# A change to a kernel

A Trainium2 kernel in raw Bass. Each change is traced through the code before it is run; then its result is given, and at the end why.

## The inputs

From the reference program:

~~~python
D_MODEL = 1024
BATCH = 1
SEQ = 512
DEPTH = 1
MIX_WIDTH = D_MODEL
HEAD_DIM = 64
ATT_WIDTH = MIX_WIDTH // 2
ATT_HEADS = ATT_WIDTH // HEAD_DIM
IDX_HEADS = 4
IDX_DIM = HEAD_DIM
TOPK_MAX = 256
Q_BLOCK = 128
ROPE_THETA = 10000.0
INDEXER_SCALE = (IDX_HEADS ** -0.5) * (IDX_DIM ** -0.5)
SSD_WIDTH = MIX_WIDTH - ATT_WIDTH
SSD_HEAD_DIM = 64
SSD_HEADS = SSD_WIDTH // SSD_HEAD_DIM
SSD_GROUPS = 2
D_STATE = 64
CONV_WIDTH = 4
CONV_CH = SSD_WIDTH + 2 * SSD_GROUPS * D_STATE
CHUNK = 128
N_GROUPS_MOE = 4
EXPERTS_PER_GROUP = 4
N_EXPERTS = N_GROUPS_MOE * EXPERTS_PER_GROUP
TOP_K_IN_GROUP = 2
EXPERT_FF = 256
ALPHA = (2 * DEPTH) ** 0.25
BETA = (8 * DEPTH) ** -0.25
LN_EPS = 1e-5
IN_SPLIT_SIZES = (ATT_WIDTH, HEAD_DIM, HEAD_DIM, IDX_HEADS * IDX_DIM, IDX_DIM, IDX_HEADS, SSD_WIDTH, CONV_CH, SSD_HEADS)
IN_WIDTH = sum(IN_SPLIT_SIZES)
IN_SPLIT_POINTS = tuple(int(v) for v in np.cumsum(IN_SPLIT_SIZES)[:-1])
DEPTH_2 = 2
MEM_LEN = 256
RNN_WIDTH = D_MODEL
def setup_inputs(seed=0):
    out = dict(first_inputs(seed))
    for name, value in second_inputs(seed + 1).items():
        if name != "x":
            out[name + "_2"] = value
    return out
def setup_inputs(seed=0):
    import zlib
    import numpy as np
    out = dict(_drawn_inputs(seed))
    spreads = {}
    factors = {'conv_b': 5.777,
     'b_route_group': 18.599,
     'b_route_expert': 8.0,
     'conv_b_2': 6.6,
     'b_rg_2': 200.0,
     'b_ig_2': 64.0,
     'sinks_2': 24.508}
    for name, (base, spread) in spreads.items():
        noise = np.random.default_rng([zlib.crc32(name.encode()), seed]).standard_normal(out[name].shape)
        drawn = base * np.exp(spread * noise) if base else spread * noise
        out[name] = jnp.asarray(drawn.astype(out[name].dtype))
    for name, factor in factors.items():
        out[name] = (out[name] * factor).astype(out[name].dtype)
    return out
~~~

## The kernel

This version passes the check below. Parts that the changes do not touch are left out, as marked.

~~~python
from contextlib import ExitStack
import numpy as np
import concourse.bass as bass
from concourse import mybir
ALU = mybir.AluOpType
ACT = mybir.ActivationFunctionType
F32 = mybir.dt.float32
F32R = mybir.dt.float32r
AX = mybir.AxisListType
P = 128
T = 512
NT = T // P
D = 1024
KD = D // P
HD = 64
# ... lines 16 to 24 left out
LAYERS, MEM = 2, 256
ALPHA2 = 4 ** 0.25
Q_HEADS2, KV_HEADS2, X_HEADS = 16, 2, 4
FF2 = 2816
XR0, GR0, QQ0, KK0, VV0, GRNN0, GATT0 = 0, 1024, 2048, 3072, 3200, 3328, 4352
SLAB, RING = 1024, 3
# ... lines 31 to 33 left out
FF_HALVES = ((0, 12), (12, 10))
L_BASE = N_FIRST + N_EXPERT * EXPERTS
SLABS = L_BASE + LAYERS * N_LAYER
CONSTS = [("ident", 128), ("rot1", 128), ("dup", 128), ("duprot", 128), ("rot2", 128), ("swap", 128),
# ... lines 38 to 50 stand in the diff
              "taps0", "convolved", "activated", "sp_in", "sp_exp", "sp_sum", "sp_log", "sp_done",
# ... lines 52 to 58 stand in the diff
    eye = np.eye(P, dtype=np.float32)
    c["ident"] = eye
    rot1, rot2, dup, swap = (np.zeros((P, P), np.float32) for _ in range(4))
# ... lines 62 to 88 left out
    turned = (np.arange(P) % HD < 16)[:, None]
# ... lines 90 to 92 left out
def build(nc, A, out):
    KB = 1024
    top = [(nc.sbuf_base + 63) // 64 * 64]
    def place(name, shape, dtype=F32, offset=None):
        size = 4 * int(np.prod(shape[1:]))
        if offset is None:
            offset, top[0] = top[0], (top[0] + size + 63) // 64 * 64
        else:
            offset = arena + offset * KB
        return nc.alloc_sbuf_tensor_at(name, shape, dtype, offset=offset)
    w_raw = place("w_raw", [P, RING, SLAB])
    w_hi = place("w_hi", [P, RING, SLAB], F32R)
    w_lo = place("w_lo", [P, RING, SLAB], F32R)
    res = place("res", [P, NT, D])
    x_hi = place("x_hi", [P, KD, T], F32R)
    x_lo = place("x_lo", [P, KD, T], F32R)
# ... lines 109 to 114 left out
    lam = place("lam", [P, 8, KD])
# ... lines 116 to 124 left out
    vbuf = place("vbuf", [P, 2, T])
# ... lines 126 to 140 left out
    consts = {}
    at = 0
    for name, width in CONSTS:
        consts[name] = const[:, at:at + width]
        at += width
    ident = consts["ident"]
    ps = nc.alloc_psum_tensor("ps", [P, 8, 512], F32)
# ... lines 148 to 173 left out
    qf = place("qf", [P, 8, T], F32, 0)
    kr = place("kr", [P, T], F32, 16)
    ks = place("ks", [P, 2, T], F32, 18)
    vr = place("vr", [P, T], F32, 22)
    vt2 = place("vt2", [P, NT, P], F32, 24)
    sc2 = place("sc2", [P, 2, 2, 256], F32, 26)
    pt2 = place("pt2", [P, 2, 2, 256], F32, 30)
    ot2 = place("ot2", [P, NT, D], F32, 34)
    oh2 = place("oh2", [P, KD, T], F32R, 50)
# ... lines 183 to 188 stand in the diff
    ga = place("ga", [P, KD, T], F32, 66)
    t8 = place("t8", [P, KD, T], F32, 34)
    t4 = place("t4", [P, 4, T], F32, 82)
# ... lines 192 to 194 left out
    mem_h = place("mem_h", [P, KD, MEM], F32R, 8)
    mem_l = place("mem_l", [P, KD, MEM], F32R, 16)
    kc = place("kc", [P, KD, MEM], F32, 24)
    vc = place("vc", [P, 2, D], F32, 32)
    qc = place("qc", [P, KD, T], F32, 40)
# ... lines 200 to 204 left out
    fh = place("fh", [P, 12, T], F32R, 0)
    fl = place("fl", [P, 12, T], F32R, 24)
    fsg = place("fsg", [P, 2, 2, T], F32, 48)
    fhd = place("fhd", [P, 2, T], F32, 56)
# ... lines 209 to 221 left out
    with ExitStack() as ctx:
# ... lines 223 to 229 left out
        hi_done, lo_done, slab_used = sem("hi_done"), sem("lo_done"), sem("slab_used")
# ... lines 231 to 243 left out
        def view(w):
            return w.rearrange("(k p) n -> p k n", p=P)
        def f_pair(v, c0, width=256):
            for h in range(2):
                yield v[:, 4 * h:4 * h + 4, c0:c0 + width]
        def rows(v, ks_, c0=0):
# ... lines 250 to 265 left out
        def expert_down(e):
            v = view(A["w_down"][0][e])
            for h in range(2):
# ... lines 269 to 275 stand in the diff
                yield from f_pair(view(A["w_br_attn_2"][l]), 256 * p)
# ... lines 277 to 284 left out
            for p in range(4):
                yield from f_pair(w, GRNN0 + 256 * p)
# ... lines 287 to 296 stand in the diff
                for p in range(n // 2):
                    yield from f_pair(wi, 128 * c0 + 256 * p)
# ... lines 299 to 301 left out
        def _(sync):
            slab = Count()
            def load(src):
                slot = slab.n % RING
# ... lines 306 to 335 left out
            def low(slot, value):
                pool.wait_ge(hi_done, value)
                pool.tensor_tensor(w_lo[:, slot, :], w_raw[:, slot, :], w_hi[:, slot, :].bitcast(F32),
                                   ALU.subtract).then_inc(lo_done, 1)
# ... lines 340 to 345 left out
        def _(pe):
            slab, phase = Count(), Count()
            used_later = [False]
            def mm(o, a, b, first=True, last=True, inc=None):
                ins = pe.matmul(o, a, b, start=first, stop=last)
                if inc is not None:
                    assert not used_later[0]
                    ins.then_inc(s[inc], 1)
                elif used_later[0]:
                    ins.then_inc(slab_used, 1)
                    used_later[0] = False
                return ins
            def flip(o, a, inc=None):
                n = a.shape[0]
                ins = pe.transpose(o, a, ident[:n, :n])
                if inc is not None:
                    assert not used_later[0]
                    ins.then_inc(s[inc], 1)
                elif used_later[0]:
                    ins.then_inc(slab_used, 1)
                    used_later[0] = False
            def flush():
                if used_later[0]:
                    pe.drain().then_inc(slab_used, 1)
                    used_later[0] = False
            def barrier():
                flush()
                pe.drain().then_inc(arrived, 1)
                pe.wait_ge(go[phase.n % 2], 1)
                pe.drain()
                phase.n += 1
            def take():
                pe.wait_ge(lo_done, slab.at(1))
                slab.n += 1
                return (slab.n - 1) % RING
            def three(o, ah, al, bh, bl, first, last, inc=None):
                mm(o, ah, bh, first, False)
                mm(o, al, bh, False, False)
                return mm(o, ah, bl, False, last, inc)
            def three_t(o, xh, xl, wh, wl, first, last, inc=None):
# ... lines 386 to 419 stand in the diff
                                inc if (t == NT - 1 and k == KD - 1) else None)
                used_later[0] = True
            def to_features(src, tiles=NT):
                for k in range(KD):
# ... lines 424 to 432 stand in the diff
                        flip(ps[:, k, t * P:t * P + P], res[:, t, k * P:k * P + P],
                             "transposed" if t == NT - 1 else None)
# ... lines 435 to 531 left out
            for c in range(NT):
# ... lines 533 to 549 left out
                for g in range(S_GROUPS):
                    pe.wait_ge(s["decayed"], 2 * c + g + 1)
                    for h in range(4):
                        q = (g * 4 + h) * HD
                        mm(ps[:, 4, q:q + HD], lm[:, g, h, :], xdt[:, c, q:q + HD],
                           inc="chunk_products" if (h == 3 and g == 1) else None)
            barrier()
            to_features(ot1)
# ... lines 558 to 565 stand in the diff
                pair_f((0, 1), x_hi, x_lo, inc="gates_full")
                if e is not None:
                    pe.wait_ge(s["hidden"], 2 * e + 2)
                pair_f((2, 3), x_hi, x_lo, inc="ups_full")
            def down(e):
                flush()
                pe.wait_ge(s["hidden_lo"], 2 * e + 2)
                for half in range(2):
                    slot = take()
                    for t in range(NT):
                        pe.wait_ge(s["downs_free"], 8 * e + (4 * half + t + 1))
                        tk = slice(t * P, t * P + P)
# ... lines 578 to 584 left out
            pe.sem_inc(s["downs_free"], 4)
# ... lines 586 to 589 left out
            slab.leave()
# ... lines 591 to 616 stand in the diff
                    lo, w = max(i - 1, 0) * P, width2(unit)
# ... lines 618 to 621 left out
                def values2(unit, h, j):
                    kv = HD * (unit[1] // 4)
# ... lines 624 to 641 stand in the diff
                barrier()
                for g in range(2):
                    for h in range(2):
                        slot = take()
                        for q in range(4):
# ... lines 647 to 650 left out
                            for kk in range(2):
                                k, col = 4 * h + 2 * blk + kk, (2 * blk + kk) * 256 + c * P
# ... lines 653 to 676 stand in the diff
                    for h in range(2):
# ... lines 678 to 686 left out
                to_features(ot3)
# ... lines 688 to 707 stand in the diff
        def _(act):
            slab, phase = Count(), Count()
            links = [0]
            def link(ins):
                links[0] += 1
                ins.then_inc(s["act_link"], 1)
                act.wait_ge(s["act_link"], links[0])
            def barrier():
                act.drain().then_inc(arrived, 1)
                act.wait_ge(go[phase.n % 2], 1)
# ... lines 718 to 728 stand in the diff
                    act.activation(w_hi[:, n % RING, :], w_raw[:, n % RING, :], ACT.Copy).then_inc(hi_done, 1)
                    slab.n += 1
            def load(*pairs):
                for dst, src in pairs:
                    act.dma_start(dst, src).then_inc(s["params_landed"], 16)
            def high_parts(hi, nt=T, affine=None):
# ... lines 735 to 773 left out
            def softplus(e, x, log, u):
                act.wait_ge(s["sp_in"], 1)
                act.activation(e, x, ACT.Exp, scale=-1.0).then_inc(s["sp_exp"], 1)
                act.wait_ge(s["sp_sum"], 1)
                act.activation(log, u, ACT.Ln).then_inc(s["sp_log"], 1)
            def per_feature(name, l):
                return A[name + "_f"][l]
            def load_norm(g, b, l):
                load((gain[:, 0, :], A[g][l].partition_broadcast(P)), (gain[:, 1, :], A[b][l].partition_broadcast(P)),
                     (gain_f[:, 0, :], per_feature(g, l)), (gain_f[:, 1, :], per_feature(b, l)))
# ... lines 784 to 787 left out
            def norm_high_parts():
                high_parts(x_hi, affine=lambda k: (gain_f[:, 0, k:k + 1], gain_f[:, 1, k:k + 1]))
# ... lines 790 to 866 left out
            high_parts(oh1, affine=lambda k: (1.0, 0.0) if k < 4 else (norm_w[:, k - 4:k - 3], 0.0))
# ... lines 868 to 879 stand in the diff
            act.wait_ge(s["gate_in"], 1)
# ... lines 881 to 899 left out
            barrier()
# ... lines 901 to 937 stand in the diff
                        act.wait_ge(s["products"], 4 * p + c + 1)
                        if p >= 1:
                            act.wait_ge(s["banks_read"], 2 * (p - 1) + c + 1)
                        act.activation(sgm[:, c, :], ps[:, b + c, :], ACT.Sigmoid).then_inc(s["evacuated"], 1)
# ... lines 942 to 968 left out
                for j in range(8):
# ... lines 970 to 972 left out
                    act.activation(vbuf[:, j % 2, :], ps[:, j, :], ACT.Sigmoid, bias=gate_bias[:, 1, j:j + 1])\
                       .then_inc(s["i_done"], 1)
                    if j % 4 == 3:
                        split(1)
# ... lines 977 to 999 stand in the diff
                    for j in (2 * p, 2 * p + 1):
                        act.wait_ge(s["chunk_ready"], j + 1)
                        act.activation(mh[:, j, :], mg[:, j, :], ACT.Copy).then_inc(s["hi_ready"], 1)
                    split(2)
# ... lines 1004 to 1016 stand in the diff
# ... lines 1017 to 1019 left out
                for t in range(2):
# ... lines 1021 to 1060 stand in the diff
        def _(dve):
            phase = Count()
            links = [0]
            def link(ins):
                links[0] += 1
                ins.then_inc(s["dve_link"], 1)
                dve.wait_ge(s["dve_link"], links[0])
            def barrier():
                dve.wait_ge(arrived, 2)
                dve.drain()
                dve.sem_clear(phase_range)
                dve.sem_clear(arrived)
                dve.sem_clear(go[1 - phase.n % 2])
                dve.drain().then_inc(go[phase.n % 2], 1)
                phase.n += 1
                links[0] = 0
            def low_parts(hi, lo, source, nt=T, count=KD):
                for k in range(count):
                    dve.wait_ge(s["hi_ready"], k + 1)
                    dve.tensor_tensor(lo[:, k, 0:nt], source(k), hi[:, k, 0:nt].bitcast(F32), ALU.subtract)\
                       .then_inc(s["lo_ready"], 1)
            def from_banks(nt=T):
                return lambda k: ps[:, k, 0:nt]
# ... lines 1084 to 1164 left out
            def residual_gain(scale=None):
                for t in range(NT):
                    ins = dve.tensor_tensor(res[:, t, :], res[:, t, :], gain[:, 0, :], ALU.mult)
                link(ins)
                for t in range(NT):
                    ins = dve.tensor_tensor(res[:, t, :], res[:, t, :], gain[:, 1, :], ALU.add)
                link(ins)
                if scale is not None:
                    link(dve.tensor_scalar(res[:, :, :], res[:, :, :], scale, None, ALU.mult))
# ... lines 1174 to 1179 left out
                dve.tensor_tensor(rl[:, 0, :], ps[:, j, :], sin, ALU.mult).then_inc(s["banks_read"], 1)
# ... lines 1181 to 1293 left out
            low_parts(oh1, ol1, from_vbuf)
# ... lines 1295 to 1301 stand in the diff
                                   route_b[:, :].unsqueeze(1).broadcast_to([P, NT, 20]), ALU.add))
# ... lines 1303 to 1342 left out
                    dve.tensor_tensor(ehd[:, c, :], esg[:, c, :], ps[:, 2 + c, :], ALU.mult).then_inc(s["hidden"], 1)
# ... lines 1344 to 1347 left out
            def expert_sum(e):
                for half in range(2):
                    for t in range(NT):
# ... lines 1351 to 1353 left out
                        dve.scalar_tensor_tensor(y, ps[:, 4 + t, :], gate, y, ALU.mult, ALU.add)\
                           .then_inc(s["downs_free"], 1)
# ... lines 1356 to 1358 left out
                expert_hidden(e + 1)
# ... lines 1360 to 1387 stand in the diff
                attention(UNITS2, width2, sc2, mask2, HD ** -0.5,
                          lambda unit: heads(ot2[:, unit[0], P * unit[1]:P * unit[1] + P], 2),
# ... lines 1390 to 1396 stand in the diff
                        dve.wait_ge(s["evacuated"], 2 * p + c + 1)
                        dve.wait_ge(s["products"], 4 * p + 2 + c + 1)
                        dve.tensor_tensor(mg[:, 2 * p + c, :], sgm[:, c, :], ps[:, b + 2 + c, :], ALU.mult)\
                           .then_inc(s["banks_read"], 1)
                barrier()
                for j in range(8):
                    dve.wait_ge(s["taps0"], j + 1)
                    for back in (1, 2, 3):
                        ins = dve.scalar_tensor_tensor(xc2[:, j, back:T], t4[:, j % 4, 0:T - back],
# ... lines 1406 to 1408 left out
                    ins.then_inc(s["convolved"], 1)
                low_parts(yh, yl, lambda k: xc2[:, k, :])
                barrier()
                for j in range(8):
                    dve.wait_ge(s["i_done"], j + 1)
                    dve.tensor_tensor(xc2[:, j, :], xc2[:, j, :], vbuf[:, j % 2, :], ALU.mult).then_inc(s["i_used"], 1)
# ... lines 1415 to 1439 stand in the diff
                    for c in range(2):
                        j = 2 * p + c
                        dve.wait_ge(s["evacuated"], j + 1)
# ... lines 1443 to 1445 left out
                        dve.wait_ge(s["banks_read"], j + 1)
                        dve.tensor_tensor(mg[:, j, :], mg[:, j, :], vbuf[:, c, :], ALU.add).then_inc(s["chunk_ready"], 1)
                    for j in (2 * p, 2 * p + 1):
                        dve.wait_ge(s["hi_ready"], j + 1)
                        dve.tensor_tensor(ml[:, j, :], mg[:, j, :], mh[:, j, :].bitcast(F32), ALU.subtract)
# ... lines 1451 to 1461 stand in the diff
                barrier()
                low_parts(oh3, ol3, from_banks())
# ... lines 1464 to 1505 stand in the diff
          "w_ig_2", "w_br_rnn_2", "w_br_attn_2", "sinks_2", "w_out_2", "ln1_g_2", "ln1_b_2",
# ... lines 1507 to 1529 left out
~~~

## The check

Each version is built for the chip and then run in the instruction-level simulator with its race detector on. The run must end, and the outputs must be finite and agree with the reference within bounds. A version can fail by a data race, a semaphore race, a deadlock, NaN or inf, wrong values, a read of memory that it has not written, or a refusal by the build. The simulator fills memory that was never written with NaN and refuses most reads of bytes that still belong to an earlier tile.

## Change 1, to the kernel above

~~~diff
--- before.py
+++ after.py
@@ -38,13 +38,13 @@
           ("tri", 128), ("cmask", 128), ("cmask_t", 128), ("swamask", 256), ("one", 128),
           ("cos1", T), ("sin1", T), ("cos2", T), ("sin2", T)]
 NCONST = sum(n for _, n in CONSTS)
-LAYER_BARRIERS = 20
+LAYER_BARRIERS = 12
 PHASE_SEMS = ("params_landed", "act_link", "dve_link",
               "products",
               "evacuated",
               "banks_read",
               "transposed", "hi_ready", "lo_ready", "chunk_ready",
-              "turned",
+              "small_products", "turned",
               "scores", "scores_read", "maxima", "probs", "sink_exp", "probs_t", "probs_t_copied", "values", "values_read",
               "summed", "variance", "deviation", "normalised",
               "relu", "relu_used", "dt_products",
@@ -52,7 +52,7 @@
               "cumulated", "decay_in", "decays", "tokens_x",
               "cb_products", "decay_masked", "decay_exp", "decayed", "chunk_products", "state_ready",
               "square_sum", "gate_in", "gate_exp",
-              "gates_full", "ups_full", "silu_done", "hidden", "hidden_hi", "hidden_lo", "downs_full", "downs_free",
+              "first_half_summed", "gates_full", "ups_full", "silu_done", "hidden", "hidden_hi", "hidden_lo", "downs_full", "downs_free",
               "r_done", "i_done", "i_used", "tanh_done", "decay_done", "mult2", "mult", "gelu_done")
 def tables():
     c = {}
@@ -183,6 +183,7 @@
     ol2 = place("ol2", [P, KD, T], F32R, 66)
     sgm = place("sgm", [P, 2, T], F32, 82)
     mg = place("mg", [P, KD, T], F32, 0)
+    gg = place("gg", [P, KD, T], F32, 50)
     xc2 = place("xc2", [P, KD, T], F32, 16)
     yh = place("yh", [P, KD, T], F32R, 34)
     yl = place("yl", [P, KD, T], F32R, 50)
@@ -269,7 +270,7 @@
                 yield v[:, :, 512 * h:512 * h + 512]
         def layer_slabs(l):
             w = view(A["w_in_2"][l])
-            for c0 in [*range(QQ0, KK0, 256), KK0]:
+            for c0 in [KK0, *range(QQ0, KK0, 256)]:
                 yield from f_pair(w, c0)
             for p in range(4):
                 yield from f_pair(w, GATT0 + 256 * p)
@@ -287,10 +288,10 @@
                 yield from f_pair(view(A["w_br_rnn_2"][l]), 256 * p)
             yield from rows(view(A["w_out_2"][l]), range(KD))
             for p in range(4):
+                yield from f_pair(view(A["cq_w_2"][l]), 256 * p)
+            for p in range(4):
                 yield from f_pair(view(A["ckv_w_2"][l]), 256 * p)
             yield from rows(view(A["ckv_w_2"][l]), range(KD), D)
-            for p in range(4):
-                yield from f_pair(view(A["cq_w_2"][l]), 256 * p)
             yield from rows(view(A["co_w_2"][l]), range(KD))
             wi, wo = view(A["ffn_wi_2"][l]), view(A["ffn_wo_2"][l])
             for c0, n in FF_HALVES:
@@ -386,34 +387,48 @@
                 mm(o, xh, wh, first, False)
                 mm(o, xh, wl, False, False)
                 return mm(o, xl, wh, False, last, inc)
-            def pair_f(banks, xh, xl, width=256, nt=T, inc="products"):
+            def pair_f(banks, xh, xl, width=256, nt=T, inc="products", follow=False):
                 for h in range(2):
                     slot = take()
                     for c, m in enumerate((P, width - P)):
                         for kk in range(4):
                             k, col, end = 4 * h + kk, kk * width + c * P, kk == 3
+                            if follow and c == 0:
+                                pe.wait_ge(s["lo_ready"], k + 1)
                             ins = three(ps[:m, banks[c], 0:nt], w_hi[:, slot, col:col + m], w_lo[:, slot, col:col + m],
                                         xh[:, k, 0:nt], xl[:, k, 0:nt], k == 0, k == 7,
                                         inc if (h == 1 and end) else None)
                             if h == 0 and end and c == 1:
                                 ins.then_inc(slab_used, 1)
                 used_later[0] = True
-            def rows_t(xh, xl, n, tiles=NT):
-                for k in range(n):
+            def rows_t(xh, xl, n, tiles=NT, norm=True):
+                def part(t, half, k, slot):
+                    tk, wk = slice(t * P, t * P + P), slice(512 * half, 512 * half + 512)
+                    return three_t(ps[:, 2 * t + half, :], xh[:, k, tk], xl[:, k, tk], w_hi[:, slot, wk],
+                                   w_lo[:, slot, wk], k == 0, k == n - 1,
+                                   "products" if (k == n - 1 and half == 1) else None)
+                single = n - RING if norm else n
+                for k in range(single):
                     slot = take()
                     for t in range(tiles):
                         for half in range(2):
-                            tk, wk = slice(t * P, t * P + P), slice(512 * half, 512 * half + 512)
-                            ins = three_t(ps[:, 2 * t + half, :], xh[:, k, tk], xl[:, k, tk],
-                                          w_hi[:, slot, wk], w_lo[:, slot, wk], k == 0, k == n - 1,
-                                          "products" if (k == n - 1 and half == 1) else None)
+                            ins = part(t, half, k, slot)
                     if k < n - 1:
                         ins.then_inc(slab_used, 1)
-                used_later[0] = True
-            def narrow_t(bank, width, step, inc):
+                used_later[0] = not norm
+                if norm:
+                    slots = [take() for _ in range(RING)]
+                    for t in range(tiles):
+                        for half in range(2):
+                            for i, slot in enumerate(slots):
+                                part(t, half, single + i, slot)
+                    pe.drain().then_inc(slab_used, RING)
+            def narrow_t(bank, width, step, inc, follow=False):
                 slot = take()
                 for t in range(NT):
                     for k in range(KD):
+                        if follow and t == 0:
+                            pe.wait_ge(s["lo_ready"], k + 1)
                         tk, wk = slice(t * P, t * P + P), slice(k * width, k * width + width)
                         three_t(ps[:, bank, t * step:t * step + width], x_hi[:, k, tk], x_lo[:, k, tk],
                                 w_hi[:, slot, wk], w_lo[:, slot, wk], k == 0, k == KD - 1,
@@ -424,9 +439,9 @@
                     for t in range(tiles):
                         flip(ps[:, k, t * P:t * P + P], src[:, t, k * P:k * P + P],
                              "transposed" if t == tiles - 1 else None)
-            def normed_to_features():
-                flush()
-                pe.wait_ge(s["summed"], NT)
+            def normed_to_features(banks_in_use=True):
+                if banks_in_use:
+                    pe.wait_ge(s["summed"], NT)
                 for t in range(NT):
                     pe.wait_ge(s["normalised"], t + 1)
                     for k in range(KD):
@@ -558,8 +573,7 @@
             barrier()
             rows_t(oh1, ol1, KD)
             normed_to_features()
-            barrier()
-            narrow_t(7, 20, 32, "products")
+            narrow_t(7, 20, 32, "products", follow=True)
             def up(e):
                 if e is not None:
                     pe.wait_ge(s["silu_done"], 2 * e + 2)
@@ -591,26 +605,42 @@
             slab.n += (EXPERTS - 2) * N_EXPERT
             down(EXPERTS - 1)
             barrier()
+            normed_to_features(banks_in_use=False)
             barrier()
             with pe.Fori(0, LAYERS) as l:
                 slab.enter(l * N_LAYER)
                 n0, b0 = slab.n, phase.n
-                to_features(res)
-                barrier()
+                smalls = [0]
+                def small_bank():
+                    n = smalls[0]
+                    smalls[0] += 1
+                    if n >= 2:
+                        pe.wait_ge(s["banks_read"], n - 1)
+                    return ps[:, 6 + n % 2, :]
+                def turn(source, evacuated):
+                    bank = small_bank()
+                    pe.wait_ge(s["evacuated"], evacuated)
+                    mm(bank, consts["rot2"], source, inc="small_products")
+                pair_f((0, 1), x_hi, x_lo)
+                pair_f((2, 3), x_hi, x_lo)
+                flush()
+                turn(kr[:, :], 1)
+                pe.wait_ge(s["evacuated"], 2)
+                bank = small_bank()
+                for t in range(NT):
+                    flip(bank[:, t * P:t * P + P], vr[:, t * P:t * P + P], "small_products" if t == NT - 1 else None)
+                pair_f((4, 5), x_hi, x_lo)
+                flush()
+                bank = small_bank()
+                pe.wait_ge(s["turned"], 1)
+                mm(bank, consts["swap"], ks[:, 0, :], inc="small_products")
                 for p in range(4):
-                    pair_f((2 * p, 2 * p + 1), x_hi, x_lo)
-                pe.wait_ge(s["evacuated"], 2)
-                pair_f((0, 1), x_hi, x_lo)
-                barrier()
-                for c in range(8):
-                    mm(ps[:, c, :], consts["rot2"], qf[:, c, :], inc="products")
-                pe.wait_ge(s["banks_read"], 1)
-                mm(ps[:, 0, :], consts["rot2"], kr[:, :], inc="products")
-                pe.wait_ge(s["banks_read"], 2)
-                for t in range(NT):
-                    flip(ps[:, 1, t * P:t * P + P], vr[:, t * P:t * P + P], "products" if t == NT - 1 else None)
-                pe.wait_ge(s["turned"], 9)
-                mm(ps[:, 2, :], consts["swap"], ks[:, 0, :], inc="products")
+                    if p < 2:
+                        pe.wait_ge(s["evacuated"], 2 * p + 2)
+                        pair_f((2 * p, 2 * p + 1), x_hi, x_lo)
+                        flush()
+                    for c in (2 * p, 2 * p + 1):
+                        turn(qf[:, c, :], 3 + c)
                 barrier()
                 def scores2(u, unit):
                     i, p = unit
@@ -624,18 +654,19 @@
                     return vt2[:, max(unit[0] - 1, 0) + j, kv:kv + HD]
                 attention(UNITS2, width2, sc2, pt2, scores2, values2)
                 barrier()
-                to_features(ot2)
-                barrier()
-                def gated(xh, xl):
+                def gated(xh, xl, follow=False):
                     for p in range(4):
                         b = 4 * (p % 2)
                         if p >= 2:
                             pe.wait_ge(s["evacuated"], 2 * (p - 1))
+                        if follow and p < 2:
+                            pe.wait_ge(s["lo_ready"], b + 2)
                         pair_f((b, b + 1), x_hi, x_lo)
                         if p >= 2:
                             pe.wait_ge(s["banks_read"], 2 * (p - 1))
-                        pair_f((b + 2, b + 3), xh, xl)
-                gated(oh2, ol2)
+                        pair_f((b + 2, b + 3), xh, xl, follow=follow and p == 0)
+                to_features(ot2)
+                gated(oh2, ol2, follow=True)
                 barrier()
                 for p in range(4):
                     pair_f((2 * p, 2 * p + 1), x_hi, x_lo)
@@ -653,24 +684,22 @@
                                 three(ps[:, j, :], w_hi[:, slot, col:col + P], w_lo[:, slot, col:col + P],
                                       yh[:, k, :], yl[:, k, :], kk == 0, kk == 1, "products" if kk == 1 else None)
                         used_later[0] = True
-                barrier()
                 for p in range(4):
+                    pe.wait_ge(s["i_done"], 2 * p + 2)
                     pair_f((2 * p, 2 * p + 1), x_hi, x_lo)
                 barrier()
                 gated(yh, yl)
                 barrier()
                 rows_t(mh, ml, KD)
                 normed_to_features()
+                for p in range(4):
+                    pair_f((2 * p, 2 * p + 1), x_hi, x_lo, follow=p == 0)
                 barrier()
                 to_features(mt, tiles=2)
-                barrier()
                 for p in range(4):
-                    pair_f((2 * p, 2 * p + 1), mem_h, mem_l, nt=MEM)
+                    pair_f((2 * p, 2 * p + 1), mem_h, mem_l, nt=MEM, follow=p == 0)
                 pe.wait_ge(s["evacuated"], 4)
-                rows_t(mem_h, mem_l, KD, tiles=2)
-                barrier()
-                for p in range(4):
-                    pair_f((2 * p, 2 * p + 1), x_hi, x_lo)
+                rows_t(mem_h, mem_l, KD, tiles=2, norm=False)
                 barrier()
                 def scores3(u, unit):
                     i, p = unit
@@ -688,20 +717,27 @@
                 barrier()
                 rows_t(oh3, ol3, KD)
                 normed_to_features()
-                barrier()
-                for c0, n in FF_HALVES:
+                pairs = 0
+                for half, (c0, n) in enumerate(FF_HALVES):
                     for p in range(n // 2):
-                        b = 4 * (p % 2)
-                        if p >= 2:
-                            pe.wait_ge(s["silu_done"], 2 * (p - 1))
-                        pair_f((b, b + 1), x_hi, x_lo, inc="gates_full")
-                        if p >= 2:
-                            pe.wait_ge(s["hidden"], 2 * (p - 1))
+                        b = 4 * (pairs % 2)
+                        if half and p < 2:
+                            pe.wait_ge(s["first_half_summed"], 2 * p + 1)
+                        elif p >= 2:
+                            pe.wait_ge(s["silu_done"], 2 * (pairs - 1))
+                        pair_f((b, b + 1), x_hi, x_lo, inc="gates_full", follow=pairs == 0)
+                        if half and p < 2:
+                            pe.wait_ge(s["first_half_summed"], 2 * p + 2)
+                        elif p >= 2:
+                            pe.wait_ge(s["hidden"], 2 * (pairs - 1))
                         pair_f((b + 2, b + 3), x_hi, x_lo, inc="ups_full")
+                        pairs += 1
                     flush()
-                    pe.wait_ge(s["hidden_lo"], n)
-                    rows_t(fh, fl, n)
-                    barrier()
+                    pe.wait_ge(s["hidden_lo"], 2 * pairs)
+                    if half:
+                        barrier()
+                    rows_t(fh, fl, n, norm=half == 1)
+                normed_to_features()
                 barrier()
                 assert (slab.n - n0, phase.n - b0) == (N_LAYER, LAYER_BARRIERS), (slab.n - n0, phase.n - b0)
         @block.scalar
@@ -718,11 +754,9 @@
                 act.drain()
                 phase.n += 1
                 links[0] = 0
-            def split(count, end=None):
+            def split(count):
                 for _ in range(count):
                     n = slab.n
-                    if end is not None and n >= end:
-                        return
                     act.wait_ge(raw_landed[n % RING], slab.turns * 16 + 16 * (n // RING + 1))
                     if slab.looped or n >= RING:
                         act.wait_ge(slab_used, slab.at(1 - RING))
@@ -868,12 +902,12 @@
             barrier()
             load_norm("ln1_g", "ln1_b", 0)
             load((route_b[:, :], A["b_route"][0].partition_broadcast(P)))
-            split(7)
+            split(KD - RING)
             deviations()
             act.wait_ge(s["params_landed"], 16 * 5)
+            split(RING)
             norm_high_parts()
-            barrier()
-            act.wait_ge(s["products"], 1)
+            act.wait_ge(s["products"], NT + 1)
             act.activation(rt[:, :, 0:20], ps[:, 7, 0:P].rearrange("p (t n) -> p t n", t=NT)[:, :, 0:20], ACT.Copy)\
                .then_inc(s["evacuated"], 1)
             split(N_FIRST + RING - slab.n)
@@ -901,37 +935,30 @@
             load_norm("ln2_g", "ln2_b", 0)
             deviations()
             act.wait_ge(s["params_landed"], 16 * 4)
+            norm_high_parts()
             barrier()
             with act.Fori(0, LAYERS) as l:
                 slab.enter(l * N_LAYER, l * (N_LAYER // RING))
                 end = slab.n + N_LAYER
+                split(RING)
                 load((taps[:, :, :], per_feature("conv_w_2", l)),
                      (tap_bias[:, :], per_feature("conv_b_2", l)),
                      (gate_bias[:, 0, :], per_feature("b_rg_2", l)),
                      (gate_bias[:, 1, :], per_feature("b_ig_2", l)),
                      (lam[:, 0, :], per_feature("lru_lambda_2", l)),
                      (sink[:, :], A["sinks_2"][l].partition_broadcast(P)))
-                split(RING)
-                high_parts(x_hi)
                 act.wait_ge(s["params_landed"], 16 * 6)
-                barrier()
+                softplus(lam[:, 2, :], lam[:, 1, :], lam[:, 4, :], lam[:, 3, :])
                 for j in range(10):
                     act.wait_ge(s["products"], j + 1)
-                    dst = qf[:, j, :] if j < 8 else (kr[:, :] if j == 8 else vr[:, :])
-                    act.activation(dst, ps[:, j % 8, :], ACT.Copy).then_inc(s["evacuated"], 1)
+                    dst = qf[:, j - 2, :] if j >= 2 else (kr[:, :] if j == 0 else vr[:, :])
+                    act.activation(dst, ps[:, (j % 6), :], ACT.Copy).then_inc(s["evacuated"], 1)
                     if j % 2:
                         split(2)
                 barrier()
-                softplus(lam[:, 2, :], lam[:, 1, :], lam[:, 4, :], lam[:, 3, :])
-                act.wait_ge(s["products"], 10)
-                act.activation(vt2[:, :, :], ps[:, 1, :].rearrange("p (t n) -> p t n", t=NT), ACT.Copy)
-                act.wait_ge(s["products"], 11)
-                act.activation(ks[:, 1, :], ps[:, 2, :], ACT.Copy)
-                barrier()
                 attention(UNITS2, width2, sc2, pt2, sinks=True)
                 barrier()
                 high_parts(oh2)
-                barrier()
                 def gates_of(p):
                     b = 4 * (p % 2)
                     for c in range(2):
@@ -977,23 +1004,23 @@
                 for j in range(8):
                     act.activation(t8[:, j, :], ga[:, j, :], ACT.Tanh, scale=lam[:, 6, j:j + 1])\
                        .then_inc(s["tanh_done"], 1)
+                act.wait_ge(s["tanh_done"], 8)
                 for j in range(8):
                     act.activation(ga[:, j, :], ga[:, j, :], ACT.Exp, scale=lam[:, 7, j:j + 1])\
                        .then_inc(s["decay_done"], 1)
+                split(2)
                 for j in range(8):
                     act.wait_ge(s["mult2"], j + 1)
                     act.activation(t8[:, j, :], t8[:, j, :], ACT.Sqrt).then_inc(s["mult"], 1)
-                barrier()
+                for p in range(4):
+                    for j in (2 * p, 2 * p + 1):
+                        act.wait_ge(s["products"], 16 + j + 1)
+                        act.activation(gg[:, j, :], ps[:, j, :], ACT.Gelu_apprx_tanh).then_inc(s["gelu_done"], 1)
+                    if p:
+                        split(2)
                 for j in range(8):
-                    act.wait_ge(s["products"], j + 1)
-                    if j >= 4:
-                        act.wait_ge(s["chunk_ready"], j - 3)
-                    act.activation(t4[:, j % 4, :], ps[:, j, :], ACT.Gelu_apprx_tanh).then_inc(s["gelu_done"], 1)
-                    if j % 2:
-                        split(2)
-                        for i in (j - 1, j):
-                            act.wait_ge(s["chunk_ready"], i + 1)
-                            act.activation(yh[:, i, :], xc2[:, i, :], ACT.Copy).then_inc(s["hi_ready"], 1)
+                    act.wait_ge(s["chunk_ready"], j + 1)
+                    act.activation(yh[:, j, :], xc2[:, j, :], ACT.Copy).then_inc(s["hi_ready"], 1)
                 barrier()
                 for p in range(4):
                     gates_of(p)
@@ -1004,13 +1031,18 @@
                 barrier()
                 load_norm("ln1_g_2", "ln1_b_2", l)
                 load((mt[:, :, :], A["mem_2"][0].rearrange("(t p) d -> p t d", p=P)))
-                split(8)
+                split(KD - RING)
                 deviations()
                 act.wait_ge(s["params_landed"], 16 * 5)
+                split(RING)
                 norm_high_parts()
+                for j in range(8):
+                    act.wait_ge(s["products"], NT + j + 1)
+                    act.activation(qc[:, j, :], ps[:, j, :], ACT.Copy)
+                    if j % 2:
+                        split(2)
                 barrier()
                 high_parts(mem_h, nt=MEM)
-                barrier()
                 for j in range(8):
                     act.wait_ge(s["products"], j + 1)
                     act.activation(kc[:, j, :], ps[:, j, 0:MEM], ACT.Copy).then_inc(s["evacuated"], 1)
@@ -1021,40 +1053,40 @@
                     act.wait_ge(s["products"], 8 + t + 1)
                     act.activation(vc[:, t, :].rearrange("p (h n) -> p h n", h=2), ps[:, 2 * t:2 * t + 2, :], ACT.Copy)
                 barrier()
-                for j in range(8):
-                    act.wait_ge(s["products"], j + 1)
-                    act.activation(qc[:, j, :], ps[:, j, :], ACT.Copy)
-                    if j % 2:
-                        split(2)
-                barrier()
                 attention(UNITS3, width3, sc3, pt3)
                 barrier()
                 high_parts(oh3)
                 barrier()
                 load_norm("ln2_g_2", "ln2_b_2", l)
-                split(8)
+                split(KD - RING)
                 deviations()
                 act.wait_ge(s["params_landed"], 16 * 4)
+                split(RING)
                 norm_high_parts()
-                barrier()
+                pairs = 0
                 for half, (c0, n) in enumerate(FF_HALVES):
                     for p in range(n // 2):
-                        b = 4 * (p % 2)
+                        b = 4 * (pairs % 2)
                         for c in range(2):
-                            act.wait_ge(s["gates_full"], 2 * p + c + 1)
-                            if p >= 2:
-                                act.wait_ge(s["hidden"], 2 * (p - 2) + c + 1)
-                            act.activation(fsg[:, p % 2, c, :], ps[:, b + c, :], ACT.Silu).then_inc(s["silu_done"], 1)
-                        split(2, end)
+                            act.wait_ge(s["gates_full"], 2 * pairs + c + 1)
+                            if pairs >= 2:
+                                act.wait_ge(s["hidden"], 2 * (pairs - 2) + c + 1)
+                            act.activation(fsg[:, pairs % 2, c, :], ps[:, b + c, :], ACT.Silu)\
+                               .then_inc(s["silu_done"], 1)
+                        split(2)
                         for c in range(2):
-                            act.wait_ge(s["hidden"], 2 * p + c + 1)
+                            act.wait_ge(s["hidden"], 2 * pairs + c + 1)
                             act.activation(fh[:, 2 * p + c, :], fhd[:, c, :], ACT.Copy).then_inc(s["hidden_hi"], 1)
-                        split(2, end)
-                    split(n, end)
-                    barrier()
-                load_norm("ln3_g_2", "ln3_b_2", l)
+                        split(2)
+                        pairs += 1
+                    if half == 0:
+                        load_norm("ln3_g_2", "ln3_b_2", l)
+                        split(n)
+                act.wait_ge(s["params_landed"], 16 * 8)
+                barrier()
+                split(FF_HALVES[1][1] - RING)
                 deviations()
-                act.wait_ge(s["params_landed"], 16 * 4)
+                norm_high_parts()
                 barrier()
                 assert slab.n == end
         @block.vector
@@ -1295,7 +1327,6 @@
             barrier()
             layer_norm(ALPHA1)
             low_parts(x_hi, x_lo, from_vbuf)
-            barrier()
             residual_gain(ALPHA1)
             dve.wait_ge(s["evacuated"], 1)
             link(dve.tensor_tensor(rt[:, :, 0:20], rt[:, :, 0:20],
@@ -1360,28 +1391,34 @@
             expert_sum(EXPERTS - 1)
             barrier()
             layer_norm(1.0, in_banks=False)
-            dve.wait_ge(s["params_landed"], 16 * 4)
-            dve.wait_ge(s["normalised"], NT)
-            residual_gain()
+            low_parts(x_hi, x_lo, from_vbuf)
             barrier()
             with dve.Fori(0, LAYERS) as l:
-                low_parts(x_hi, x_lo, from_banks())
-                barrier()
-                barrier()
+                dve.wait_ge(s["params_landed"], 16 * 6)
                 link(dve.tensor_scalar(lam[:, 0, :], lam[:, 0, :], -1.0, None, ALU.mult))
                 softplus_start(lam[:, 0, :], lam[:, 1, :])
                 softplus_end(lam[:, 0, :], lam[:, 2, :], lam[:, 3, :], lam[:, 4, :], lam[:, 5, :], lam[:, 6, :])
                 link(dve.tensor_scalar(lam[:, 7, :], lam[:, 6, :], -8.0, None, ALU.mult))
                 link(dve.tensor_scalar(lam[:, 6, :], lam[:, 6, :], 8.0, None, ALU.mult))
-                for j in range(9):
-                    raw, dst = (qf[:, j, :], qf[:, j, :]) if j < 8 else (kr[:, :], ks[:, 0, :])
-                    dve.wait_ge(s["products"], j + 1)
-                    dve.tensor_tensor(vbuf[:, 0, :], ps[:, j % 8, :], consts["sin2"], ALU.mult)\
+                turned = [0]
+                def turn(n, raw, dst):
+                    dve.wait_ge(s["small_products"], n + 1)
+                    dve.tensor_tensor(vbuf[:, 0, :], ps[:, 6 + n % 2, :], consts["sin2"], ALU.mult)\
                        .then_inc(s["banks_read"], 1)
                     link(dve.tensor_tensor(vbuf[:, 1, :], raw, consts["cos2"], ALU.mult))
-                    dve.wait_ge(s["banks_read"], j + 1)
+                    dve.wait_ge(s["banks_read"], n + 1)
                     dve.tensor_tensor(dst, vbuf[:, 0, :], vbuf[:, 1, :], ALU.add).then_inc(s["turned"], 1)
-                    dve.wait_ge(s["turned"], j + 1)
+                    turned[0] += 1
+                    dve.wait_ge(s["turned"], turned[0])
+                turn(0, kr[:, :], ks[:, 0, :])
+                dve.wait_ge(s["small_products"], 2)
+                dve.tensor_copy(vt2[:, :, :], ps[:, 7, :].rearrange("p (t n) -> p t n", t=NT))\
+                   .then_inc(s["banks_read"], 1)
+                dve.wait_ge(s["small_products"], 3)
+                dve.tensor_copy(ks[:, 1, :], ps[:, 6, :]).then_inc(s["banks_read"], 1)
+                for c in range(8):
+                    turn(3 + c, qf[:, c, :], qf[:, c, :])
+                residual_gain()
                 barrier()
                 def mask2(unit):
                     return consts["swamask"] if unit[0] else consts["swamask"][:, P:2 * P]
@@ -1390,7 +1427,6 @@
                           lambda unit: sink[:, 2 * unit[1]:2 * unit[1] + 2])
                 barrier()
                 low_parts(oh2, ol2, from_banks())
-                barrier()
                 for p in range(4):
                     b = 4 * (p % 2)
                     for c in range(2):
@@ -1415,25 +1451,25 @@
                 dve.wait_ge(s["i_used"], 8)
                 for j in range(8):
                     dve.wait_ge(s["tanh_done"], j + 1)
-                    link(dve.tensor_scalar(vbuf[:, 0, :], t8[:, j, :], 1.0, None, ALU.add))
-                    link(dve.reciprocal(vbuf[:, 1, :], vbuf[:, 0, :]))
-                    dve.scalar_tensor_tensor(t8[:, j, :], t8[:, j, :], 2.0, vbuf[:, 1, :], ALU.mult, ALU.mult)\
+                    dve.wait_ge(s["decay_done"], j + 1)
+                    if j >= 2:
+                        dve.wait_ge(s["mult2"], j - 1)
+                    link(dve.tensor_tensor(vbuf[:, j % 2, :], ga[:, j, :], ga[:, j, :], ALU.mult))
+                    dve.scalar_tensor_tensor(t8[:, j, :], vbuf[:, j % 2, :], 1.0, t8[:, j, :], ALU.add, ALU.mult)\
                        .then_inc(s["mult2"], 1)
-                    dve.wait_ge(s["mult2"], j + 1)
+                def low(j):
+                    dve.wait_ge(s["hi_ready"], j + 1)
+                    dve.tensor_tensor(yl[:, j, :], xc2[:, j, :], yh[:, j, :].bitcast(F32), ALU.subtract)
                 for j in range(8):
                     dve.wait_ge(s["mult"], j + 1)
                     link(dve.tensor_tensor(xc2[:, j, :], xc2[:, j, :], t8[:, j, :], ALU.mult))
-                    dve.wait_ge(s["decay_done"], j + 1)
                     link(dve.tensor_tensor_scan(t8[:, j, :], ga[:, j, :], xc2[:, j, :], 0.0, ALU.mult, ALU.add))
-                    link(dve.tensor_copy(xc2[:, j, :], t8[:, j, :]))
-                barrier()
-                for j in range(8):
                     dve.wait_ge(s["gelu_done"], j + 1)
-                    dve.tensor_tensor(xc2[:, j, :], xc2[:, j, :], t4[:, j % 4, :], ALU.mult).then_inc(s["chunk_ready"], 1)
-                    if j % 2:
-                        for i in (j - 1, j):
-                            dve.wait_ge(s["hi_ready"], i + 1)
-                            dve.tensor_tensor(yl[:, i, :], xc2[:, i, :], yh[:, i, :].bitcast(F32), ALU.subtract)
+                    dve.tensor_tensor(xc2[:, j, :], t8[:, j, :], gg[:, j, :], ALU.mult).then_inc(s["chunk_ready"], 1)
+                    if j >= 2:
+                        low(j - 2)
+                low(6)
+                low(7)
                 barrier()
                 for p in range(4):
                     b = 4 * (p % 2)
@@ -1451,11 +1487,9 @@
                 barrier()
                 layer_norm(ALPHA2)
                 low_parts(x_hi, x_lo, from_vbuf)
+                residual_gain()
                 barrier()
                 low_parts(mem_h, mem_l, from_banks(MEM), nt=MEM)
-                residual_gain()
-                barrier()
-                barrier()
                 barrier()
                 attention(UNITS3, width3, sc3, lambda unit: None, 256 ** -0.5,
                           lambda unit: heads(ot3[:, unit[0], 512 * unit[1]:512 * unit[1] + 512], 2))
@@ -1464,42 +1498,37 @@
                 barrier()
                 layer_norm(ALPHA2)
                 low_parts(x_hi, x_lo, from_vbuf)
-                barrier()
+                residual_gain()
+                pairs = 0
                 for half, (c0, n) in enumerate(FF_HALVES):
-                    if half == 0:
-                        residual_gain()
                     for p in range(n // 2):
-                        b = 4 * (p % 2)
+                        b = 4 * (pairs % 2)
                         for c in range(2):
-                            j = 2 * p + c
+                            j = 2 * pairs + c
                             dve.wait_ge(s["silu_done"], j + 1)
                             dve.wait_ge(s["ups_full"], j + 1)
-                            if p >= 1:
+                            if pairs >= 1:
                                 dve.wait_ge(s["hidden_hi"], j - 1)
                                 dve.wait_ge(s["hidden_lo"], j - 1)
-                            dve.tensor_tensor(fhd[:, c, :], fsg[:, p % 2, c, :], ps[:, b + 2 + c, :], ALU.mult)\
+                            dve.tensor_tensor(fhd[:, c, :], fsg[:, pairs % 2, c, :], ps[:, b + 2 + c, :], ALU.mult)\
                                .then_inc(s["hidden"], 1)
                         for c in range(2):
-                            j = 2 * p + c
+                            j, chunk = 2 * pairs + c, 2 * p + c
                             dve.wait_ge(s["hidden_hi"], j + 1)
-                            dve.tensor_tensor(fl[:, j, :], fhd[:, c, :], fh[:, j, :].bitcast(F32), ALU.subtract)\
+                            dve.tensor_tensor(fl[:, chunk, :], fhd[:, c, :], fh[:, chunk, :].bitcast(F32), ALU.subtract)\
                                .then_inc(s["hidden_lo"], 1)
+                        pairs += 1
                     if half == 0:
                         for t in range(NT):
-                            dve.wait_ge(s["products"], t + 1)
+                            dve.wait_ge(s["products"], NT + t + 1)
                             y = res[:, t, :].rearrange("p (a b) -> p a b", a=2)
-                            dve.scalar_tensor_tensor(y, y, ALPHA2, ps[:, 2 * t:2 * t + 2, :], ALU.mult, ALU.add)
-                    else:
-                        for t in range(NT):
-                            dve.wait_ge(s["products"], t + 1)
-                            y = res[:, t, :].rearrange("p (a b) -> p a b", a=2)
-                            dve.tensor_tensor(y, y, ps[:, 2 * t:2 * t + 2, :], ALU.add)
-                    barrier()
-                layer_norm(1.0, in_banks=False)
-                dve.wait_ge(s["params_landed"], 16 * 4)
-                dve.wait_ge(s["normalised"], NT)
-                residual_gain()
-                barrier()
+                            dve.scalar_tensor_tensor(y, y, ALPHA2, ps[:, 2 * t:2 * t + 2, :], ALU.mult, ALU.add)\
+                               .then_inc(s["first_half_summed"], 1)
+                barrier()
+                layer_norm(1.0)
+                low_parts(x_hi, x_lo, from_vbuf)
+                barrier()
+            residual_gain()
             dve.drain().then_inc(finished, 1)
 _PLAIN = ["x", "w_in", "dt_bias", "a_log", "d_skip", "w_out", "ln1_g", "ln1_b",
           "w_gate", "w_up", "w_down", "ln2_g", "ln2_b", "mem_2", "w_in_2", "w_rg_2",
~~~

### Trace

1. Hunks in order.
- Barriers per layer 20→12; semaphores `small_products` and `first_half_summed`.
- `gg` placed at 50 KiB.
- KK0 slabs first; `cq_w_2` ahead of `ckv_w_2`.
- `pair_f` and `narrow_t` gain `follow`; `rows_t` keeps its last three slabs together.
- Barriers go before `narrow_t`, before the cross-attention queries, and before the feed-forward.
- The layer head uses banks 0-5 for projections and 6/7 for turns.
- `gated(..., follow=True)` follows `to_features(ot2)` directly.
- The recurrent phase merges with the gelu projections.
- Scalar `split` calls are regrouped; Vector's `residual_gain` moves; the feed-forward halves share a phase.

2. Do the barrier counts agree? PE per layer: turns 1, attention 2, gated 3, convolution input 4, recurrence 5, gated 6, norm with queries 7, memory 8, attention 9, `to_features(ot3)` 10, mid feed-forward 11, end 12. Scalar and Vector reach the same twelve: Scalar's mid one follows `16 * 8`, and Vector's follows the half loop. Twelve is even, so `go[phase.n % 2]` keeps its parity around the loop. No mismatch.

3. Layer head. Scalar evacuates `ps[:, (j % 6), :]`: j=0 bank 0 to `kr`, j=1 bank 1 to `vr`, j=6 bank 0, j=9 bank 3. Before reusing banks 0,1 PE waits `evacuated` 2; before 2,3 it waits 4. `turn(qf[:, c, :], 3 + c)` needs j=c+2, whose count is c+3. Small banks: n=0 bank 6, n=1 bank 7, n=2 bank 6 after `banks_read` 1, n=10 after 9. Vector increments eleven times in that order and reads `ps[:, 6 + n % 2, :]`. These counts match.

4. Recurrence. `gg` and `yl` share 50-66 KiB. Gelu j waits `products` 16+j+1, so the gate matmuls that read `yl` are past, since matmuls complete in program order. `yl[j]` is written in `low(j)` after `hi_ready` j+1, which follows `chunk_ready` j+1, set by the instruction that reads `gg[j]`. `yh[j]` overlays `t8[j]`; Scalar writes it after the same `chunk_ready`. Bank reuse waits `i_done` 2p+2. With y the tanh argument and a = exp(-y), (1+a²)·tanh(y) = 1-a², as the removed formula gave. `vbuf` slot j%2 is rewritten after `mult2` j-1. Sound.

5. Feed-forward. Pair 6 uses b=0, and waits `first_half_summed` 1 for banks 0,1 and 2 for banks 2,3; pair 7 uses b=4 and waits 3, 4. First-half products are counts 5..8 after the norm's four, matching `NT + t + 1`. Splits: 24+12+20+7 = 63, plus three ahead = 66 = 36+30. The ln3 load overwrites `gain` after Scalar has waited on `hidden`, which Vector issues after the linked `residual_gain`; `params_landed` is awaited at 128. Closed.

6. Now the removed barrier before `narrow_t(7, 20, 32, "products", follow=True)`. `normed_to_features` executes `flip(ps[:, k, t * P:t * P + P], res...)`, so feature chunk 7 sits in bank 7. Scalar's `norm_high_parts()` calls `high_parts(x_hi, affine=...)`, the reader of those chunks; Vector subtracts with `from_vbuf`. The body of `high_parts` is left out, but `vbuf` is `[P, 2, T]`, so the eight affine chunks cannot all be staged there before the first is consumed.

7. Which wait holds PE's first write? For t=0, k=0: `pe.wait_ge(s["lo_ready"], k + 1)`, that is 1. The matmul then starts a group on `ps[:, 7, 0:20]`. `lo_ready` 1 says chunk 0 has been split; it says nothing of chunk 7. The wait for 8 is met only at k=7, after seven k steps have written bank 7.

8. Could `take()` supply the order? The narrow slab is the ninth of the phase. Scalar runs `split(KD - RING)`, then `split(RING)` before `norm_high_parts()`; with three slabs ahead at the phase start, that makes eleven, including the narrow one. Its `lo_done` depends on the Pool subtraction and, through `hi_done`, on that split, not on `norm_high_parts()`. The `slab_used` releases come from `rows_t`'s drain, which also precedes the transposes. No edge to the bank 7 read arises.

9. Could the `transposed` or `products` counts help? Scalar waits on those; PE does not wait on Scalar's last chunk. So PE writes bank 7, partitions 0-127, while Scalar's read of chunk 7 is outstanding. The Trainium skill's PSUM page says any two engines on the same bank and quadrant must be kept apart, and that the hardware neither arbitrates nor stalls. The overwritten columns would also damage tokens 0-19 of chunk 7.

10. Is `pair_f` with `follow` equally exposed? With banks 0,1: bank 0 is written after `lo_ready` 1 (chunk 0 consumed), and bank 1 after `lo_ready` 4. That covers the feed-forward, query and memory uses; later pairs come after count 8.

11. `gated(oh2, ol2, follow=True)`: p=0 waits `lo_ready` 2, then fills banks 0,1. Next `pair_f((2, 3), ..., follow=True)` writes bank 2 at k=0 under a wait for 1. `low_parts(oh2, ol2, from_banks())` reads bank 2 for chunk 2, and its completion is `lo_ready` 3. The first bank 2 write has only count 2 behind it. The matmuls on banks 0,1 take time but give no order. Bank 3 is written after count 4. A second missing edge, later in the run.

12. Correction to step 10's scope: what is safe there is the low bank pair; the follow wait protects a bank b only when b+1 has been counted before its first write. Banks 7 and 2 fail that rule.

13. Weighing: no stalled wait or illegal operand appears in the printed lines. The missing order in the expert router, bank 7, is met first, before the layer loop; the bank 2 case follows. The forecast is a data race in PSUM between PE's router matmul and Scalar's read of transposed chunk 7. The residual doubt is the hidden body of `high_parts`.

Verdict before the run: it fails with a data race (chance of passing: 6 in 100).

### Result

The version failed with a data race.

~~~text
PsumBankConflict: PSUM bank conflict (core 0): Activation READ(ps) and the earlier PE WRITE(ps) both use PSUM bank 7, partitions 0-31, and nothing orders them: the earlier instruction is PE instruction #1163 and engine Activation is only synchronized with PE instructions through #1148.
Prior Instruction I-3067 :  PE Matmult out=[dt.float32@ps_set+3584:[[4096, 128], [1, 20]]] in=[dt.float32r@w_hi_50_set+80:[[3072, 128], [1, 20]], dt.float32r@x_lo_54_set+2048:[[4096, 128], [1, 128]]] start_tensor_calc=False stop_tensor_calc=False tile_size=(128, 128) tile_position=(0, 0) 
Current Instruction I-9453 : ACT Activation wait:S[lo_ready]>=6 out=[dt.float32@vbuf_71_set+512:[[1024, 128], [1, 512]]] in=[dt.float32@ps_set+3584:[[4096, 128], [1, 512]], dt.float32@gain_f_57_set+15:[[16, 128], [1, 1]], dt.float32@gain_f_57_set+7:[[16, 128], [1, 1]], 0] func=ActivationFunctionType.Identity  update:S[act_link]++1
~~~

## Trying a fix

Steps 6 to 9 found this: PE #1163, a router matmul, writes bank 7 while Activation, synchronised only through #1148, still reads chunk 7 under `lo_ready` 6. The bank needs `lo_ready` 8. Step 11's bank 2 needs its own wait too.

~~~diff
--- before.py
+++ after.py
@@ -426,8 +426,8 @@
             def narrow_t(bank, width, step, inc, follow=False):
                 slot = take()
+                if follow:
+                    pe.wait_ge(s["lo_ready"], KD)
                 for t in range(NT):
                     for k in range(KD):
-                        if follow and t == 0:
-                            pe.wait_ge(s["lo_ready"], k + 1)
                         tk, wk = slice(t * P, t * P + P), slice(k * width, k * width + width)
                         three_t(ps[:, bank, t * step:t * step + width], x_hi[:, k, tk], x_lo[:, k, tk],
@@ -665,4 +665,6 @@
                         if p >= 2:
                             pe.wait_ge(s["banks_read"], 2 * (p - 1))
+                        if follow and p == 0:
+                            pe.wait_ge(s["lo_ready"], b + 4)
                         pair_f((b + 2, b + 3), xh, xl, follow=follow and p == 0)
                 to_features(ot2)
~~~

`lo_ready` 8 follows Vector's last subtraction, which follows Scalar's read of bank 7, so the router starts on a free bank. The wait for 4 in `gated` likewise covers banks 2 and 3. Scalar and Vector reach both counts without any later PE instruction, so neither wait should deadlock, and no barrier or slab count changes. The remaining risk is a fault that the early stop hid in the large layer rewrite, or one in left-out helpers. Chance of passing: 80 in 100.

The patched version passed the check.

The run confirms that the patched version builds and passes the check, race detector included; it was not run on a chip. The patch cures the router's fault and gives up its chunk-by-chunk start. The message calls the PE write "earlier", so Activation's read came after it rather than "still" running. Bank 2 needs count 3, so waiting for 4 adds one. That hunk was not tested alone. "Without any later PE instruction" guesses at left-out lines.

## Why change 1 failed

The deciding rule is in the PSUM page and the message: two engines on one bank and quadrant must be ordered, whatever data each of them needs. Before the change, a barrier stood between the transposes' evacuation and the router projection.

A chip would be harmed: the bytes overlap, so chunk 7 can be read already overwritten, and a simultaneous access raises `PSUM_COLLISION` and mostly gives the reader wrong data.

The trace in hindsight. The forecast was right, and steps 6 and 7 decided it. Step 6 inferred the staging from the shape of `vbuf`; the message shows the bank 7 read going to `vbuf`, which settles that doubt. Step 11's missing edge was never reached, so no run showed it. The patched version does not have it: the wait for `b + 4` with `p == 0` stands before the first write to banks 2 and 3.

To carry over. When a barrier is replaced by per-chunk waits, compare each output bank's first write with the count that proves that bank's old chunk was read. With one chunk per bank, read in order, a wait that counts chunks 0 to k proves only banks 0 to k read, so a consumer whose first write goes to bank 7 needs all eight.
